# A change to a kernel

A Trainium2 kernel in raw Bass. Each change is traced through the code before it is run; then its result is given, and at the end why.

## The inputs

From the reference program:

~~~python
D_MODEL = 1024
BATCH = 1
SEQ = 1024
DEPTH = 1
CHUNK = 64
Q_BLOCK = 128
A_HEADS = 8
A_HEAD_DIM = 64
B_Q_HEADS = 16
B_KV_HEADS = 2
B_GROUP = B_Q_HEADS // B_KV_HEADS
B_HEAD_DIM = 64
WINDOW = 128
WINDOW_CHUNKS = WINDOW // CHUNK
NUM_BUCKETS = 32
MAX_DISTANCE = 128
TOTAL_HEADS = A_HEADS + B_Q_HEADS
D_FF = 4 * D_MODEL
DEEPNORM_ALPHA = (2 * DEPTH) ** 0.25
DEEPNORM_BETA = (8 * DEPTH) ** -0.25
LN_EPS = 1e-5
NEG_INF = -1e30
A_QK_WIDTH = A_HEADS * 2 * A_HEAD_DIM
A_V_WIDTH = A_HEADS * 2 * A_HEAD_DIM
B_Q_WIDTH = B_Q_HEADS * B_HEAD_DIM
B_KV_WIDTH = B_KV_HEADS * B_HEAD_DIM
IN_WIDTH = 2 * A_QK_WIDTH + A_V_WIDTH + B_Q_WIDTH + 2 * B_KV_WIDTH + 2 * D_MODEL
kernel_name = 'hybrid_diffattn_swa_sink_gated_deepnorm'
_drawn_inputs = setup_inputs
def setup_inputs(seed: int = 0) -> dict:
    key = jax.random.key(seed)
    ks = jax.random.split(key, 24)
    nrm = jax.random.normal
    f_in = D_MODEL ** -0.5
    col_scale = jnp.concatenate([
        jnp.ones((2 * A_QK_WIDTH,)), jnp.full((A_V_WIDTH,), DEEPNORM_BETA),
        jnp.ones((B_Q_WIDTH + B_KV_WIDTH,)), jnp.full((B_KV_WIDTH,), DEEPNORM_BETA),
        jnp.ones((2 * D_MODEL,))]) * f_in
    return {
        'x': nrm(ks[0], (BATCH, SEQ, D_MODEL)),
        'ln_in_g': 1.0 + 0.02 * nrm(ks[1], (D_MODEL,)),
        'ln_in_b': 0.02 * nrm(ks[2], (D_MODEL,)),
        'rel_bias': 0.5 * nrm(ks[3], (NUM_BUCKETS, TOTAL_HEADS)),
        'w_in': nrm(ks[4], (DEPTH, D_MODEL, IN_WIDTH)) * col_scale,
        'lambda_q1': 0.1 * nrm(ks[5], (DEPTH, A_HEAD_DIM)),
        'lambda_k1': 0.1 * nrm(ks[6], (DEPTH, A_HEAD_DIM)),
        'lambda_q2': 0.1 * nrm(ks[7], (DEPTH, A_HEAD_DIM)),
        'lambda_k2': 0.1 * nrm(ks[8], (DEPTH, A_HEAD_DIM)),
        'subln_g': 1.0 + 0.02 * nrm(ks[9], (DEPTH, 2 * A_HEAD_DIM)),
        'sinks': 0.5 * nrm(ks[10], (DEPTH, B_Q_HEADS)),
        'w_branch_a': nrm(ks[11], (DEPTH, A_V_WIDTH, D_MODEL)) * (DEEPNORM_BETA * A_V_WIDTH ** -0.5),
        'w_branch_b': nrm(ks[12], (DEPTH, B_Q_WIDTH, D_MODEL)) * (DEEPNORM_BETA * B_Q_WIDTH ** -0.5),
        'w_out': nrm(ks[13], (DEPTH, D_MODEL, D_MODEL)) * (DEEPNORM_BETA * f_in),
        'ln1_g': 1.0 + 0.02 * nrm(ks[14], (DEPTH, D_MODEL)),
        'ln1_b': 0.02 * nrm(ks[15], (DEPTH, D_MODEL)),
        'w_ff1': nrm(ks[16], (DEPTH, D_MODEL, D_FF)) * (DEEPNORM_BETA * f_in),
        'w_ff2': nrm(ks[17], (DEPTH, D_FF, D_MODEL)) * (DEEPNORM_BETA * D_FF ** -0.5),
        'ln2_g': 1.0 + 0.02 * nrm(ks[18], (DEPTH, D_MODEL)),
        'ln2_b': 0.02 * nrm(ks[19], (DEPTH, D_MODEL)),
    }
def setup_inputs(seed=0):
    import zlib
    import numpy as np
    out = dict(_drawn_inputs(seed))
    spreads = {}
    factors = {'lambda_q1': 200.0,
     'lambda_k1': 5.041,
     'lambda_q2': 7.362,
     'lambda_k2': 8.0,
     'subln_g': 26.971,
     'sinks': 200.0,
     'w_branch_b': 14.882,
     'ln1_g': 7.881,
     'ln1_b': 7.885,
     'ln2_g': 24.738,
     'ln2_b': 24.024}
    for name, (base, spread) in spreads.items():
        noise = np.random.default_rng([zlib.crc32(name.encode()), seed]).standard_normal(out[name].shape)
        drawn = base * np.exp(spread * noise) if base else spread * noise
        out[name] = __import__('jax').numpy.asarray(drawn.astype(out[name].dtype))
    for name, factor in factors.items():
        out[name] = (out[name] * factor).astype(out[name].dtype)
    return out
~~~

## The kernel

This version passes the check below. Parts that the changes do not touch are left out, as marked.

~~~python
import math
from contextlib import ExitStack
import numpy as np
import concourse.bass as bass
from concourse import mybir
F32 = mybir.dt.float32
F32R = mybir.dt.float32r
ALU = mybir.AluOpType
ACT = mybir.ActivationFunctionType
P = 128
SEQ = 1024
DM = 1024
KT = DM // P
NT = SEQ // P
HALF = 512
# ... lines 16 to 21 left out
D_FF = 4 * DM
FF_STEPS = D_FF // (2 * P)
ALPHA = 2.0 ** 0.25
# ... lines 25 to 30 left out
Q_A, K_A, V_A, Q_B, K_B, V_B, G_A, G_B = 0, 1024, 2048, 3072, 4096, 4224, 4352, 5376
TILES = ([(k, h) for h in range(A_HEADS) for k in ("qa", "ka", "va")]
# ... lines 33 to 35 left out
TILE = {t: n for n, t in enumerate(TILES)}
FF0 = TILE[("ff", 0)]
# ... lines 38 to 55 left out
MLP_FREED = freed(False, 2 * FF0 - 1)
BATCHES = []
for _h in range(A_HEADS):
    for _i in range(NT):
        if _i > 0:
            BATCHES += [("pa", _h, _i - 1, b) for b in range(1 + (_i - 1) // 4)]
        elif _h > 0:
# ... lines 63 to 67 left out
BATCHES += [("pb", s, b) for s in range(B_STEPS) for b in range(2 if s % NT else 1)]
BATCHES += [(kind, t, b) for kind in ("ya", "h1") for t in range(NT) for b in range(2)]
BATCH = {b: n for n, b in enumerate(BATCHES)}
SCORES = [("a", h, i, m, c) for h in range(A_HEADS) for i in range(NT) for c in range(1 + i // 4) for m in range(2)]
# ... lines 72 to 77 stand in the diff
    o_spill = nc.dram_tensor("o_spill", (SEQ, DM), F32, kind="Internal").ap()
    mix_spill = nc.dram_tensor("mix_spill", (KT, P, SEQ), F32, kind="Internal").ap()
    bias_line = nc.dram_tensor("bias_line", (A_HEADS + B_HEADS, LINE), F32, kind="Internal").ap()
    bias_rows = nc.dram_tensor("bias_rows", (A_HEADS + B_HEADS, P, LINE), F32, kind="Internal").ap()
    with ExitStack() as ctx:
        def sb(name, shape, dt=F32):
            return ctx.enter_context(nc.sbuf_tensor(name, shape, dt))
        def sem(name):
            return ctx.enter_context(nc.semaphore(name))
        y_at = -(-nc.sbuf_base // 32) * 32
        y = [sb("y_hi", [P, KT, SEQ], F32R), sb("y_lo", [P, KT, SEQ], F32R)]
        aux = [nc.alloc_sbuf_tensor_at(f"aux{i}", [P, 2, SEQ], F32, offset=y_at + (i * KT + 6) * SEQ * 4) for i in range(2)]
        hT = [sb("hT_hi", [P, KT, SEQ], F32R), sb("hT_lo", [P, KT, SEQ], F32R)]
        p_more = nc.alloc_sbuf_tensor_at("p_more", [P, 2, SEQ], F32R, offset=y_at + 4 * KT * SEQ * 4)
        res = sb("res", [P, NT, DM])
        mix = sb("mix", [P, 4, SEQ])
        w_raw = sb("w_raw", [P, KT, P])
        w = [sb("w_hi", [P, 2, KT, P], F32R), sb("w_lo", [P, 2, KT, P], F32R)]
        o_buf = sb("o_buf", [P, DM])
        bias_b_buf = sb("bias_b_buf", [P, DM])
# ... lines 98 to 109 left out
        s_b = mix[:, 0:2, :].rearrange("p s k -> p (s k)")[:, 0:1568].rearrange("p (s c k) -> p s c k", s=2, c=4)
        p_b = mix[:, 2:4, 0:768]
        o_sum = o_buf[:, 0:512].rearrange("p (s e) -> p s e", s=2)
        o_rows = o_buf[:, 512:1024].rearrange("p (s e) -> p s e", s=4)
        s_a = mix[:, 0:4, :].rearrange("p (s m) k -> p s m k", m=2)
# ... lines 115 to 117 left out
        ln_mid = [mix[:, 0, :], mix[:, 1, :]]
        line_sb = mix[0:A_HEADS + B_HEADS, 2, 0:LINE]
        gb_rows = mix[0:2 * KT, 2, HALF:HALF + P]
        gb_cols = small[:, 224:224 + 2 * KT]
        h_full = mix[:, 0:2, :].rearrange("p s (j q) -> p (s j) q", j=2)
        onehot = mix[0:BUCKETS, 3, 0:LINE]
# ... lines 124 to 133 stand in the diff
        lam_e = small[:, 4:8]
        sink = small[:, 8:24]
        mean_var = small[:, 240:248]
        rstd = small[:, 252:256]
# ... lines 138 to 143 left out
        neg_mean = small[:, 248:252]
        sink_b, neg_sink = (small[:, 160 + 16 * n:176 + 16 * n].rearrange("p (g c) -> p g c", c=4) for n in range(2))
        mx4, neg_max4, sums4, inv4 = (small[:, 192 + 8 * n:200 + 8 * n].rearrange("p (s c) -> p s c", s=2) for n in range(4))
        sq_sum = small[:, 72:136].rearrange("p (t h) -> p t h", h=A_HEADS)
        std = small[:, 256:260]
# ... lines 149 to 154 stand in the diff
        gb_turned = sem("gb_turned")
        h_turned = sem("h_turned")
        h_hi = sem("h_hi")
        h_full_done = sem("h_full_done")
# ... lines 159 to 164 left out
        raw_loaded = sem("raw_loaded")
        w_hi_done = sem("w_hi_done")
        w_lo_done = sem("w_lo_done")
        gemm_done = sem("gemm_done")
        freed_act = sem("freed_act")
        freed_dve = sem("freed_dve")
# ... lines 171 to 173 left out
        tr_lo = sem("tr_lo")
# ... lines 175 to 193 left out
        ln_centred = sem("ln_centred")
        ln_gain = sem("ln_gain")
        ln_done = sem("ln_done")
# ... lines 197 to 211 left out
        res_loaded = [sem(f"res_loaded{t}") for t in range(NT)]
        wo_loaded = [sem(f"wo_loaded{t}") for t in range(KT)]
        wo_hi = sem("wo_hi")
        wo_lo = [sem("wo_lo_pool"), sem("wo_lo_dve")]
# ... lines 216 to 225 stand in the diff
        lam_dve = sem("lam_dve")
        eps_ready = sem("eps_ready")
        dve_chain = sem("dve_chain")
        stored = sem("stored")
        y_norm = sem("y_norm")
        sq_done = sem("sq_done")
        mean_ready = sem("mean_ready")
        block = ctx.enter_context(nc.Block())
# ... lines 234 to 236 left out
        def w_source(kind, n):
            cols = {"qa": Q_A, "ka": K_A, "va": V_A, "kb": K_B, "vb": V_B, "ga": G_A, "gb": G_B}
            if kind == "qb":
                src = w_in[0].rearrange("(t p) c -> p t c", p=P)
                return [(w_raw[:, :, g * HD:(g + 1) * HD],
                         src[:, :, Q_B + (n + 8 * g) * HD:Q_B + (n + 8 * g + 1) * HD]) for g in range(2)]
            if kind == "mb":
                return [(w_raw[g * HD:(g + 1) * HD, :, :],
                         w_branch_b[0, g * HALF:(g + 1) * HALF, n * P:(n + 1) * P].rearrange("(t p) c -> p t c", p=HD))
                        for g in range(2)]
            if kind in cols:
                src = w_in[0, :, cols[kind] + n * P:cols[kind] + (n + 1) * P]
            elif kind == "ma":
                src = w_branch_a[0, :, n * P:(n + 1) * P]
            else:
                src = w_ff1[0, :, n * P:(n + 1) * P]
            src = src.rearrange("(t p) c -> p t c", p=P)
            return [(w_raw[:, g * 4:g * 4 + 4, :], src[:, g * 4:g * 4 + 4, :]) for g in range(2)]
        def row(a):
# ... lines 256 to 294 left out
        def _(sp):
# ... lines 296 to 342 left out
            for n in range(2, FF0):
# ... lines 344 to 361 left out
                if n >= 3 and TILES[n - 3][0] == "mb":
# ... lines 363 to 368 left out
                    sp.dma_start(res[:, c, :], o_spill[c * P:(c + 1) * P, :]).then_inc(o_loaded[c], 16)
                if kind == "ga" and i >= 4:
                    sp.wait_ge(mix_stored[i - 4], 32)
                    sp.dma_start(mix[:, i - 4, :], mix_spill[i - 4]).then_inc(mix_loaded[i - 4], 16)
                if n >= 3 and TILES[n - 3][0] == "ma" and TILES[n - 3][1] < 4:
                    c = TILES[n - 3][1]
                    sp.wait_ge(mixed, 2 * (c + 1))
                    sp.dma_start(mix[:, c, :], mix_spill[c + 4]).then_inc(mix_loaded[c], 16)
                if kind == "ma" and i == 0:
                    sp.wait_ge(scores_read, SCORE[("b", B_STEPS // NT - 1, NT - 1, 1, 0)] + 1)
                    constants(ln_in_loaded, (ln_in[0], row(ln_in_g)), (ln_in[1], row(ln_in_b)))
                if kind == "ma" and i == KT - 1:
                    load_weights(n + 1)
                    for t in range(NT):
# ... lines 383 to 386 left out
                        sp.dma_start(mix[:, t % 4, :], w_out[0, t * P:(t + 1) * P, :]).then_inc(wo_loaded[t], 16)
# ... lines 388 to 391 left out
                    for n in (4, 5):
                        sp.wait_ge(*wo_split(n))
                    sp.dma_start(ln_mid[0], row(ln1_g)).then_inc(late_loaded, 16)
# ... lines 395 to 424 stand in the diff
            for c in range(4):
                sp.wait_ge(mix_stored[c], 32)
        @block.tensor
        def _(pe):
            def three(bank, lhs, rhs, start, stop):
                pe.matmul(bank, lhs[0], rhs[0], start=start, stop=False)
                pe.matmul(bank, lhs[0], rhs[1], start=False, stop=False)
                return pe.matmul(bank, lhs[1], rhs[0], start=False, stop=stop)
            def group(n, half, kts=range(KT)):
                g = POS[(n, half)]
                if kts[0] == 0:
                    pe.wait_ge(w_lo_done, n + 1)
                    if g >= 2:
                        act = TILES[ORDER[g - 2][0]][0] in FREED_BY_ACT
                        pe.wait_ge(freed_act if act else freed_dve, freed(act, g - 2))
                right = y if TILES[n][0] in ("ma", "mb") else hT
                for t in kts:
                    mm = three(GEMM[g % 2][:, :], [a[:, n % 2, t, :] for a in w],
                               [a[:, t, half * HALF:(half + 1) * HALF] for a in right], t == 0, t == KT - 1)
                if kts[-1] == KT - 1:
                    mm.then_inc(gemm_done, 1)
            def transposes(batch):
                n = BATCH[batch]
                if n >= 2:
                    pe.wait_ge(tr_lo, n - 1)
                for at, src in probs_tiles(batch):
                    mm = pe.transpose(TR[n % 2][:, at * P:(at + 1) * P], src, ident[:, :])
                mm.then_inc(tr_done, 1)
            def scores(units, k_slot, pieces):
                if units[1] >= 3:
                    pe.wait_ge(scores_read, units[1] - 2)
                for queries, keys, at in pieces:
                    for left, right in ((0, 0), (0, 1), (1, 0)):
                        for m in range(2):
                            rows = slice(m * HD, (m + 1) * HD)
                            mm = pe.matmul(SC[units[m] % 3][:, at:at + keys.stop - keys.start], queries[left][rows],
# ... lines 461 to 597 left out
            for n in range(KT):
                pe.wait_ge(merged_lo, 2 * n + 2)
                pe.wait_ge(*wo_split(n))
                for g in range(4):
                    t, half = g // 2, g % 2
                    mm = three(RING[g][:, :], [a[:, n, t * P:(t + 1) * P] for a in hT],
                               [a[:, n, half * HALF:(half + 1) * HALF] for a in y], n == 0, n == KT - 1)
                    if n == KT - 1:
                        mm.then_inc(ring_done, 1)
            def h1_transposed(t):
                pe.wait_ge(ln_done, NT + t + 1)
                for b in range(2):
                    transposes(("h1", t, b))
            ring = 4
            for t in range(2, NT):
                for half in range(2):
                    pe.wait_ge(ring_read, ring - 3)
                    for n in range(KT):
                        mm = three(RING[ring % 4][:, :], [a[:, n, t * P:(t + 1) * P] for a in hT],
                                   [a[:, n, half * HALF:(half + 1) * HALF] for a in y], n == 0, n == KT - 1)
                    mm.then_inc(ring_done, 1)
                    ring += 1
# ... lines 620 to 661 stand in the diff
            def split_weights(upto):
                while splits[0] <= min(upto, len(TILES) - 1):
                    n = splits[0]
                    act.wait_ge(raw_loaded, 32 * (n + 1))
                    if n >= 2:
                        act.wait_ge(gemm_done, LAST[n - 2] + 1)
                    act.activation(w[0][:, n % 2], w_raw[:, :, :], ACT.Copy).then_inc(w_hi_done, 1)
                    splits[0] += 1
            def batch_hi(batch, scale=1.0):
                act.wait_ge(tr_done, BATCH[batch] + 1)
                for dst, src in batch_views(batch, 0):
                    ins = act.activation(dst, src, ACT.Copy, scale=scale)
                ins.then_inc(tr_hi, 1)
            def group_hi(n, half):
                kind, h = TILES[n]
                g = POS[(n, half)]
                act.wait_ge(gemm_done, g + 1)
                cols = slice(half * HALF, (half + 1) * HALF)
                src = GEMM[g % 2][:, :]
                if kind == "qa":
                    act.activation(q[0][:, h % 2, cols], src, ACT.Copy, scale=SCALE).then_inc(qk_hi, 1)
                elif kind == "qb":
                    act.activation(q_b[0][:, half, h % 2, :], src, ACT.Copy, scale=SCALE).then_inc(qk_hi, 1)
                elif kind in ("ka", "kb"):
                    act.activation(k[0][:, h % 2, cols], src, ACT.Copy).then_inc(qk_hi, 1)
                elif kind in ("va", "vb"):
                    act.activation(vT[:, cols], src, ACT.Copy).then_inc(freed_act, 1)
                else:
                    act.activation(res[:, h, cols], src, ACT.Sigmoid).then_inc(freed_act, 1)
            def deviation(n):
                act.wait_ge(var_ready, n + 1)
                act.activation(std[:, n % 4:n % 4 + 1], mean_var[:, 2 * (n % 4) + 1:2 * (n % 4) + 2], ACT.Sqrt, bias=eps).then_inc(std_done, 1)
            def normed(t):
                s = t % 4
                act.wait_ge(rstd_ready, t + 1)
                act.activation(res[:, t, :], res[:, t, :], ACT.Identity, bias=neg_mean[:, s:s + 1], scale=rstd[:, s:s + 1]).then_inc(ln_done, 1)
            def tokens_hi(n):
                act.wait_ge(h_full_done, n + 1)
                act.activation(hT[0][:, n % KT, n // KT * HALF:(n // KT + 1) * HALF], h_full[:, n % 4, :], ACT.Copy).then_inc(h_hi, 1)
# ... lines 701 to 709 stand in the diff
            for t in range(4):
                deviation(t)
                if t:
                    normed(t - 1)
            normed(3)
            split_weights(0)
            for n in range(KT):
# ... lines 717 to 721 left out
                if n == 3:
                    act.wait_ge(line_done, 1)
                    act.activation(line_sb, SC[0][0:A_HEADS + B_HEADS, 0:LINE], ACT.Copy).then_inc(line_sb_done, 1)
# ... lines 725 to 744 left out
            def out_rows(n, h, i):
# ... lines 746 to 752 left out
                act.activation(unused[:, :], o_sum[:, n % 2, 0:P], ACT.Square, scale=inv[:, i % 4, 0:1],
                               accum_out=sq_sum[:, i, h:h + 1]).then_inc(sq_done, 1)
# ... lines 755 to 843 left out
            for kind in ("b", "a"):
                for c in range(KT):
# ... lines 846 to 856 left out
                    if kind == "a":
                        act.wait_ge(tr_lo, BATCH[("ya", c, 1)] + 1)
# ... lines 859 to 863 left out
                if kind == "b":
                    act.wait_ge(sq_done, A_HEADS * NT)
                    act.activation(sq_sum[:, :, :], sq_sum[:, :, :], ACT.Sqrt, bias=eps, scale=1.0 / P).then_inc(y_norm, 1)
                for c in range(KT):
                    split_weights(TILE[("m" + kind, c)] + 1)
                    if kind == "a":
                        for half in range(2):
                            if c == KT - 1 and half:
                                act.wait_ge(gemm_done, 2 * TILE[("ma", KT - 1)] + 2)
                                out_hi(0)
                            act.wait_ge(mixed, 2 * c + half + 1)
                            cols = slice(half * HALF, (half + 1) * HALF)
                            act.activation(hT[0][:, c, cols], res[:, c, cols], ACT.Copy).then_inc(merged_hi, 1)
            for n in range(1, KT):
                out_hi(n)
            for t in range(NT):
                deviation(NT + t)
                if t >= 1:
                    for b in range(2):
# ... lines 883 to 909 stand in the diff
        def _(pool):
            splits = [0]
            def split_weights(upto):
                while splits[0] <= min(upto, len(TILES) - 1):
                    n = splits[0]
                    pool.wait_ge(w_hi_done, n + 1)
                    for at in range(0, KT, 2):
                        ins = pool.tensor_tensor(w[1][:, n % 2, at:at + 2], w_raw[:, at:at + 2, :], w[0][:, n % 2, at:at + 2].bitcast(F32), ALU.subtract)
                    ins.then_inc(w_lo_done, 1)
                    splits[0] += 1
            def gain(g, t):
                pool.tensor_tensor(res[:, t, :], res[:, t, :], g, ALU.mult).then_inc(ln_gain, 1)
            def bias_a_rest(h):
                slot = h % 2
                pool.wait_ge(bias_loaded[slot], 16 * (h // 2 + 1))
                pool.tensor_copy(bias_a[:, slot, 0:SEQ - 2 * P], bias_a[:, slot, SEQ - 2 * P:SEQ - 2 * P + 1].broadcast_to([P, SEQ - 2 * P])).then_inc(bias_ready, 1)
            pool.memset(eps, EPS).then_inc(eps_ready, 1)
            split_weights(0)
            for n in range(2 * KT):
                kt, cols = n % KT, slice(n // KT * HALF, (n // KT + 1) * HALF)
                pool.wait_ge(h_hi, n + 1)
                for at in range(0, HALF, HALF // 2):
                    half_cols = slice(cols.start + at, cols.start + at + HALF // 2)
                    ins = pool.tensor_tensor(hT[1][:, kt, half_cols], h_full[:, n % 4, at:at + HALF // 2], hT[0][:, kt, half_cols].bitcast(F32), ALU.subtract)
                ins.then_inc(h_lo, 1)
# ... lines 935 to 970 left out
            def rows_in(t):
                pool.wait_ge(res_loaded[t], 16)
                for at in range(0, DM, HALF):
                    ins = pool.tensor_tensor(res[:, t, at:at + HALF], res[:, t, at:at + HALF], ln_in[0][:, at:at + HALF], ALU.mult)
                ins.then_inc(h_gained, 1)
                pool.wait_ge(h_gained, t + 1)
                for at in range(0, DM, HALF):
                    ins = pool.tensor_tensor(res[:, t, at:at + HALF], res[:, t, at:at + HALF], ln_in[1][:, at:at + HALF], ALU.add)
                ins.then_inc(h_rows, 1)
            pool.wait_ge(ln_in_loaded, 32)
            for n in WO_POOL:
                pool.wait_ge(wo_hi, n + 1)
                for at in range(0, DM, HALF):
                    ins = pool.tensor_tensor(y[1][:, n, at:at + HALF], mix[:, n % 4, at:at + HALF], y[0][:, n, at:at + HALF].bitcast(F32), ALU.subtract)
                ins.then_inc(wo_lo[0], 1)
# ... lines 986 to 1015 stand in the diff
            def link(ins):
                ticks[0] += 1
                ins.then_inc(dve_chain, 1)
                dve.wait_ge(dve_chain, ticks[0])
            def batch_lo(batch, scale=None):
                dve.wait_ge(tr_hi, BATCH[batch] + 1)
                for (dst, src), (hi, _) in zip(batch_views(batch, 1), batch_views(batch, 0)):
                    if scale is None:
                        ins = dve.tensor_tensor(dst, src, hi.bitcast(F32), ALU.subtract)
                    else:
                        ins = dve.scalar_tensor_tensor(dst, src, scale, hi.bitcast(F32), ALU.mult, ALU.subtract)
                ins.then_inc(tr_lo, 1)
            def qk_lo(n, half):
# ... lines 1029 to 1031 left out
                cols = slice(half * HALF, (half + 1) * HALF)
                if kind == "qb":
                    hi, lo = (t[:, half, h % 2, :] for t in q_b)
                else:
                    hi, lo = (t[:, h % 2, cols] for t in (q if kind == "qa" else k))
                dve.scalar_tensor_tensor(lo, GEMM[g % 2][:, :], 1.0 if kind in ("ka", "kb") else SCALE, hi.bitcast(F32), ALU.mult, ALU.subtract).then_inc(freed_dve, 1)
            def moments(n, t):
                s = n % 4
                for half in range(2):
                    ins = dve.bn_stats(stats[:, 6 * half:6 * half + 6], res[:, t, half * HALF:(half + 1) * HALF])
# ... lines 1042 to 1057 left out
            def norm(n, t, shift):
                s = n % 4
                if n < 2 * NT:
                    dve.wait_ge(var_ready, n + 1)
                    dve.scalar_tensor_tensor(res[:, t, :], res[:, t, :], neg_mean[:, s:s + 1], ln_mid[0], ALU.add, ALU.mult).then_inc(ln_gain, 1)
                dve.wait_ge(std_done, n + 1)
                link(dve.reciprocal(rstd[:, s:s + 1], std[:, s:s + 1]))
                dve.wait_ge(ln_gain, n + 1 - NT)
                dve.scalar_tensor_tensor(res[:, t, :], res[:, t, :], rstd[:, s:s + 1], shift, ALU.mult, ALU.add).then_inc(ln_done, 1)
# ... lines 1067 to 1251 left out
            for c in range(KT):
                for half in range(2):
                    cols = slice(half * HALF, (half + 1) * HALF)
# ... lines 1255 to 1257 left out
                    dve.wait_ge(freed_dve, freed(False, 2 * TILE[("ma", c)] + half))
                    dve.tensor_tensor(res[:, c, cols], res[:, c, cols], mix[:, c % 4, cols], ALU.add).then_inc(mixed, 1)
                    if c or half:
                        merged_low(2 * c + half - 1)
            for n in range(KT):
                if n not in WO_POOL:
                    dve.wait_ge(wo_hi, n + 1)
                    dve.tensor_tensor(y[1][:, n, :], mix[:, n % 4, :], y[0][:, n, :].bitcast(F32), ALU.subtract).then_inc(wo_lo[1], 1)
# ... lines 1266 to 1268 left out
            for t in range(NT):
                dve.wait_ge(h_rows, t + 1)
                for half in range(2):
                    cols = slice(half * HALF, (half + 1) * HALF)
                    dve.wait_ge(ring_done, ring + 1)
                    dve.scalar_tensor_tensor(res[:, t, cols], res[:, t, cols], ALPHA, RING[ring % 4][:, :], ALU.mult, ALU.add).then_inc(ring_read, 1)
                    ring += 1
                dve.wait_ge(ring_read, ring)
# ... lines 1277 to 1279 left out
                norm(NT + t, t, ln_mid[1])
                if t >= 1:
                    for b in range(2):
# ... lines 1283 to 1330 stand in the diff
    rel = np.arange(LINE) - NEAR
    half, exact = BUCKETS // 2, BUCKETS // 4
    n = np.abs(rel)
# ... lines 1334 to 1337 left out
def kernel(**inputs):
# ... lines 1339 to 1349 left out
    args.append(nc.dram_tensor("out_0_dram", (1, SEQ, DM), _mybir.dt.float32, kind="ExternalOutput").ap())
# ... lines 1351 to 1353 left out
~~~

## The check

Each version is built for the chip and then run in the instruction-level simulator with its race detector on. The run must end, and the outputs must be finite and agree with the reference within bounds. A version can fail by a data race, a semaphore race, a deadlock, NaN or inf, wrong values, a read of memory that it has not written, or a refusal by the build. The simulator fills memory that was never written with NaN and refuses most reads of bytes that still belong to an earlier tile.

## Change 1, to the kernel above

~~~diff
--- before.py
+++ after.py
@@ -72,6 +72,14 @@
 SCORES += [("b", s // NT, s % NT, m, 0) for s in range(B_STEPS) for m in range(2)]
 SCORE = {s: n for n, s in enumerate(SCORES)}
 HALVES = [2, 1, 1, 1, 1, 2, 2, 2]
+FF_ORDER = [(0, 0), (0, 1), (1, 1), (1, 0)]
+U_SLOT = [0, 2, 3, 5]
+PRODUCTS, QUARTER = 7, 4
+PER_STEP = PRODUCTS * QUARTER
+RING0 = 2 * NT
+TAIL0 = RING0 + PER_STEP * (FF_STEPS - 1)
+TAIL = [4, 5, 6, 7, 0, 1, 2, 3]
+TAIL_W2 = [0, 1, 5, 6]
 def program(nc, x, ln_in_g, ln_in_b, rel_bias, w_in, lambda_q1, lambda_k1, lambda_q2, lambda_k2, subln_g, sinks,
             w_branch_a, w_branch_b, w_out, ln1_g, ln1_b, w_ff1, w_ff2, ln2_g, ln2_b, bucket_onehot, identity, out):
     x_spill = nc.dram_tensor("x_spill", (SEQ, DM), F32, kind="Internal").ap()
@@ -124,10 +132,19 @@
         table = mix[0:BUCKETS, 3, 512:512 + A_HEADS + B_HEADS]
         lam_rows = mix[:, 3, 600:600 + 4 * HD].rearrange("p (n d) -> p n d", n=4)
         ln_late = [o_buf[:, :], bias_b_buf[:, :]]
-        u = [t[:, 0:4, :].rearrange("p (s n) q -> p s n q", n=2) for t in y]
-        w2 = [t[:, 4:8, :].rearrange("p (s n) c -> p s n c", n=2) for t in y]
-        w2_raw = mix[:, 0:2, :]
-        u_full = mix[:, 2:4, :]
+        y_full = [nc.alloc_sbuf_tensor_at(f"y_full{i}", [P, KT, SEQ], F32, offset=y_at + i * KT * SEQ * 4) for i in range(2)]
+        (u, w2), (u_full, w2_full) = (
+            [[t[:, :, :].rearrange("p s k -> p (s k)")[:, at:at + PRODUCTS * HALF].rearrange("p (s q) -> p s q", s=PRODUCTS) for t in pair]
+             for at in (0, PRODUCTS * HALF)] for pair in (y, y_full))
+        u_full, w2_full = u_full[1], w2_full[1]
+        first_sum = [t[:, 7, :].rearrange("p (t c) -> p t c", t=2) for t in y_full]
+        sums_of = [[first_sum[t // 2][:, t % 2, :] for t in range(QUARTER)],
+                   [mix[:, 2 + t // 2, t % 2 * HALF:(t % 2 + 1) * HALF] for t in range(QUARTER)],
+                   [res[:, 4 + t, HALF:DM] for t in range(QUARTER)],
+                   [res[:, 4 + t, 0:HALF] for t in range(QUARTER)],
+                   [mix[:, t // 2, t % 2 * HALF:(t % 2 + 1) * HALF] for t in range(QUARTER)],
+                   [res[:, t, 0:HALF] for t in range(QUARTER)],
+                   [res[:, t, HALF:DM] for t in range(QUARTER)]]
         eps = small[:, 0:1]
         neg_lam = small[:, 1:2]
         sub_g = small[:, 2:3]
@@ -149,6 +166,7 @@
         banks = [ctx.enter_context(nc.psum_tensor(f"bank{i}", [P, HALF], F32)) for i in range(8)]
         GEMM, SC, TR, PV = banks[0:2], banks[2:5], banks[5:7], banks[7]
         RING = [banks[2], banks[3], banks[4], banks[7]]
+        RING6 = RING + [banks[5], banks[6]]
         ln_in_loaded = sem("ln_in_loaded")
         table_loaded = sem("table_loaded")
         gb_loaded = sem("gb_loaded")
@@ -216,10 +234,13 @@
         late_loaded = sem("late_loaded")
         ring_done = sem("ring_done")
         ring_read = sem("ring_read")
-        w2_loaded = sem("w2_loaded")
+        w2_loaded = [sem("w2_top_loaded"), sem("w2_bottom_loaded")]
+        w2_formed = sem("w2_formed")
         w2_hi = sem("w2_hi")
         w2_lo = sem("w2_lo")
         u_full_done = sem("u_full_done")
+        u_formed = sem("u_formed")
+        folded = sem("folded")
         u_hi = sem("u_hi")
         u_lo = sem("u_lo")
         lam_act = sem("lam_act")
@@ -395,30 +416,39 @@
                     sp.dma_start(ln_mid[1], row(ln1_b)).then_inc(late_loaded, 16)
             ff1 = w_ff1[0].rearrange("(t p) c -> p t c", p=P)
             ff2 = w_ff2[0].rearrange("(n p) c -> p n c", p=P)
-            def load_step(s, tiles=2):
-                row_tile, col = s * 2, [s * (2 * P) + (n + 1) * P for n in range(tiles)]
-                if not isinstance(s, int):
-                    row_tile, col = sp.snap(row_tile), [sp.snap(c) for c in col]
-                for n in range(tiles):
-                    sp.wait_ge(w_lo_done, s * 2 + (FF0 + n + 1))
-                    for g in range(2):
-                        sp.dma_start(w_raw[:, g * 4:g * 4 + 4, :], ff1[:, g * 4:g * 4 + 4, bass.ds(col[n], P)]).then_inc(raw_loaded, 16)
-                    if n == 0:
-                        if not isinstance(s, int) or s:
-                            sp.wait_ge(w2_lo, s)
-                        else:
-                            sp.wait_ge(ln_done, 2 * NT)
-                        sp.dma_start(w2_raw, ff2[:, bass.ds(row_tile, 2), :]).then_inc(w2_loaded, 16)
-            load_step(0)
+            def load_w2(s, row):
+                if row == 0:
+                    sp.wait_ge(ring_done, s * PER_STEP + (RING0 - PER_STEP + 2 * QUARTER) if not isinstance(s, int) or s else RING0)
+                else:
+                    sp.wait_ge(ring_done, s * PER_STEP + RING0)
+                at = s * 2 + row
+                src = ff2[:, bass.ds(at if isinstance(s, int) else sp.snap(at), 1), :]
+                sp.dma_start(w2_full[:, 5 * row:5 * row + 2, :], src.rearrange("p n (h c) -> p (n h) c", h=2)).then_inc(w2_loaded[row], 16)
+            def load_ff1(s, n):
+                sp.wait_ge(w_lo_done, s * 2 + (FF0 + n))
+                col = s * (2 * P) + n * P
+                col = col if isinstance(s, int) else sp.snap(col)
+                for g in range(2):
+                    sp.dma_start(w_raw[:, g * 4:g * 4 + 4, :], ff1[:, g * 4:g * 4 + 4, bass.ds(col, P)]).then_inc(raw_loaded, 16)
+            load_ff1(0, 1)
+            load_w2(0, 0)
+            load_w2(0, 1)
+            load_ff1(0, 2)
             sp.wait_ge(h_rows, NT)
+            sp.wait_ge(ln_done, 2 * NT)
             sp.dma_start(ln_late[0], row(ln2_g)).then_inc(late_loaded, 16)
             sp.dma_start(ln_late[1], row(ln2_b)).then_inc(late_loaded, 16)
             with sp.Fori(1, FF_STEPS - 1) as s:
-                load_step(s)
-            load_step(FF_STEPS - 1, tiles=1)
+                load_w2(s, 0)
+                load_ff1(s, 1)
+                load_w2(s, 1)
+                load_ff1(s, 2)
+            load_w2(FF_STEPS - 1, 0)
+            load_ff1(FF_STEPS - 1, 1)
+            load_w2(FF_STEPS - 1, 1)
             for t in range(NT):
                 sp.wait_ge(ln_done, 2 * NT + t + 1)
-                sp.dma_start(out[0, t * P:(t + 1) * P, :], res[:, t, :]).then_inc(stored, 16)
+                sp.dma_start(out[0, TAIL[t] * P:(TAIL[t] + 1) * P, :], res[:, TAIL[t], :]).then_inc(stored, 16)
             sp.wait_ge(stored, 16 * NT)
             sp.wait_ge(spilled, 16 * NT)
             sp.wait_ge(line_dram, 16)
@@ -620,42 +650,53 @@
                     if t == 2 and half == 0:
                         h1_transposed(0)
                 h1_transposed(t - 1)
-            def hidden(s, n, half):
+            def hidden(s, k):
+                n, half = FF_ORDER[k]
                 pe.wait_ge(w_lo_done, s * 2 + (FF0 + n + 1))
-                pe.wait_ge(freed_dve, s * 4 + (MLP_FREED + 2 * n + half - 1))
+                pe.wait_ge(freed_dve, s * 4 + (MLP_FREED + k - 1))
                 for t in range(KT):
-                    mm = three(GEMM[half][:, :], [a[:, n, t, :] for a in w],
+                    mm = three(GEMM[k % 2][:, :], [a[:, n, t, :] for a in w],
                                [a[:, t, half * HALF:(half + 1) * HALF] for a in hT], t == 0, t == KT - 1)
                 mm.then_inc(gemm_done, 1)
-            def result(s, slot):
-                pe.wait_ge(u_lo, s * 4)
-                pe.wait_ge(w2_lo, s)
+            def result(s):
+                for i in range(PRODUCTS):
+                    pe.wait_ge(w2_lo, s * PRODUCTS + (i + 1))
+                    pe.wait_ge(u_lo, s * PRODUCTS + (i + 1))
+                    for t in range(QUARTER):
+                        j = i * QUARTER + t
+                        pe.wait_ge(ring_read, s * PER_STEP + (RING0 + max(j - 5, 0)))
+                        three(RING6[j % 6][:, :], [a[:, i, t * P:(t + 1) * P] for a in u],
+                              [a[:, i, :] for a in w2], True, True).then_inc(ring_done, 1)
+            def last_result():
+                s = FF_STEPS - 1
+                pe.wait_ge(w2_lo, s * PRODUCTS + 4)
                 for g in range(2 * NT):
-                    t, half = g // 2, g % 2
-                    pe.wait_ge(ring_read, s * 2 * NT + (g - 3))
+                    t, half = TAIL[g // 2], g % 2
+                    if g % NT == 0:
+                        pe.wait_ge(u_lo, s * PRODUCTS + 3 + g // NT)
+                    pe.wait_ge(ring_read, TAIL0 + max(g - 3, 0))
+                    left = [U_SLOT[k] for k in ((0, 3) if t < 4 else (1, 2))]
                     for n in range(2):
-                        mm = three(RING[g % 4][:, :], [a[:, slot, n, t * P:(t + 1) * P] for a in u],
-                                   [a[:, slot, n, half * HALF:(half + 1) * HALF] for a in w2], n == 0, n == 1)
+                        mm = three(RING[g % 4][:, :], [a[:, left[n], t % 4 * P:(t % 4 + 1) * P] for a in u],
+                                   [a[:, 5 * n + half, :] for a in w2], n == 0, n == 1)
                     mm.then_inc(ring_done, 1)
-            for n in range(2):
-                for half in range(2):
-                    if n == 0 and half == 1:
-                        pe.wait_ge(ln_done, 2 * NT)
-                        for b in range(2):
-                            transposes(("h1", NT - 1, b))
-                    if n == 0:
-                        pe.wait_ge(tr_lo, BATCH[("h1", 4 * half + 3, 1)] + 1)
-                    hidden(0, n, half)
-            def pe_step(s, slot):
-                for n in range(2):
-                    for half in range(2):
-                        hidden(s, n, half)
-                result(s, 1 - slot)
-            pe_step(1, 1)
-            with pe.Fori(1, FF_STEPS // 2) as pair:
-                for slot in range(2):
-                    pe_step(pair * 2 + slot, slot)
-            result(FF_STEPS, 1)
+            for piece in range(4):
+                n, half = FF_ORDER[piece]
+                if piece == 1:
+                    pe.wait_ge(ln_done, 2 * NT)
+                    for b in range(2):
+                        transposes(("h1", NT - 1, b))
+                if n == 0:
+                    pe.wait_ge(tr_lo, BATCH[("h1", 4 * half + 3, 1)] + 1)
+                hidden(0, piece)
+            result(0)
+            with pe.Fori(1, FF_STEPS - 1) as s:
+                for piece in range(4):
+                    hidden(s, piece)
+                result(s)
+            for piece in range(4):
+                hidden(FF_STEPS - 1, piece)
+            last_result()
         @block.scalar
         def _(act):
             splits = [0]
@@ -701,9 +742,9 @@
             def centre_last(t):
                 n = 2 * NT + t
                 act.wait_ge(mean_ready, t + 1)
-                act.activation(res[:, t, :], res[:, t, :], ACT.Identity, bias=neg_mean[:, n % 4:n % 4 + 1]).then_inc(ln_centred, 1)
+                act.activation(res[:, TAIL[t], :], res[:, TAIL[t], :], ACT.Identity, bias=neg_mean[:, n % 4:n % 4 + 1]).then_inc(ln_centred, 1)
                 act.wait_ge(ln_centred, t + 1)
-                act.activation(mix[:, 2, :], res[:, t, :], ACT.Square, accum_out=mean_var[:, 2 * (n % 4) + 1:2 * (n % 4) + 2]).then_inc(sq_done, 1)
+                act.activation(mix[:, 2, :], res[:, TAIL[t], :], ACT.Square, accum_out=mean_var[:, 2 * (n % 4) + 1:2 * (n % 4) + 2]).then_inc(sq_done, 1)
                 act.wait_ge(sq_done, A_HEADS * NT + t + 1)
                 act.activation(std[:, n % 4:n % 4 + 1], mean_var[:, 2 * (n % 4) + 1:2 * (n % 4) + 2], ACT.Sqrt, bias=eps, scale=1.0 / DM).then_inc(std_done, 1)
             act.wait_ge(eps_ready, 1)
@@ -883,27 +924,39 @@
                         batch_hi(("h1", t - 1, b))
             for b in range(2):
                 batch_hi(("h1", NT - 1, b))
-            def act_step(s, slot, split=(0, 1)):
-                for n in range(2):
-                    if n in split:
-                        act.wait_ge(gemm_done, s * 4 + 2 * (FF0 + n))
-                        act.wait_ge(raw_loaded, s * 64 + 32 * (FF0 + n + 2))
-                        act.activation(w[0][:, 1 - n], w_raw[:, :, :], ACT.Copy).then_inc(w_hi_done, 1)
-                    if n == 0:
-                        act.wait_ge(ring_done, max(s, 1) * 2 * NT if isinstance(s, int) else s * 2 * NT)
-                        act.wait_ge(w2_loaded, s * 16 + 16)
-                        act.activation(w2[0][:, slot], w2_raw, ACT.Copy).then_inc(w2_hi, 1)
-                    for half in range(2):
-                        act.wait_ge(u_full_done, s * 4 + (2 * n + half + 1))
-                        cols = slice(half * HALF, (half + 1) * HALF)
-                        act.activation(u[0][:, slot, n, cols], u_full[:, n, cols], ACT.Copy).then_inc(u_hi, 1)
-            act_step(0, 0)
-            act_step(1, 1)
-            with act.Fori(1, FF_STEPS // 2 - 1) as pair:
-                for slot in range(2):
-                    act_step(pair * 2 + slot, slot)
-            act_step(FF_STEPS - 2, 0)
-            act_step(FF_STEPS - 1, 1, split=(0,))
+            def ff1_hi(s, n):
+                act.wait_ge(gemm_done, s * 4 + (2 * FF0 + 2 * n - 2))
+                act.wait_ge(raw_loaded, s * 64 + 32 * (FF0 + n + 1))
+                act.activation(w[0][:, n % 2], w_raw[:, :, :], ACT.Copy).then_inc(w_hi_done, 1)
+            def w2_high(slot):
+                act.activation(w2[0][:, slot, :], w2_full[:, slot, :], ACT.Copy).then_inc(w2_hi, 1)
+            def u_high(slot):
+                act.activation(u[0][:, slot, :], u_full[:, slot, :], ACT.Copy).then_inc(u_hi, 1)
+            ff1_hi(0, 1)
+            with act.Fori(0, FF_STEPS - 1) as s:
+                act.wait_ge(w2_formed, s * 4 + 1)
+                w2_high(0)
+                act.wait_ge(w2_formed, s * 4 + 4)
+                for slot in range(1, PRODUCTS):
+                    w2_high(slot)
+                act.wait_ge(u_formed, s * 4 + 1)
+                for slot in (0, 1):
+                    u_high(slot)
+                act.wait_ge(u_formed, s * 4 + 3)
+                for slot in (2, 3, 4):
+                    u_high(slot)
+                ff1_hi(s, 2)
+                act.wait_ge(u_formed, s * 4 + 4)
+                for slot in (5, 6):
+                    u_high(slot)
+                ff1_hi(s, 3)
+            last = FF_STEPS - 1
+            for slot in TAIL_W2:
+                act.wait_ge(w2_loaded[slot // 5], 16 * FF_STEPS)
+                w2_high(slot)
+            for piece in range(4):
+                act.wait_ge(u_full_done, 4 * last + piece + 1)
+                u_high(U_SLOT[piece])
             for t in range(NT):
                 centre_last(t)
         @block.gpsimd
@@ -986,30 +1039,42 @@
                 rows_in(WO_POOL.index(n))
             for t in range(len(WO_POOL), NT):
                 rows_in(t)
-            def pool_step(s, slot, split=(0, 1)):
-                for n in range(2):
-                    if n in split:
-                        pool.wait_ge(w_hi_done, s * 2 + (FF0 + n + 2))
-                        pool.tensor_tensor(w[1][:, 1 - n], w_raw[:, :, :], w[0][:, 1 - n].bitcast(F32), ALU.subtract).then_inc(w_lo_done, 1)
-                    if n == 0:
-                        pool.wait_ge(w2_hi, s + 1)
-                        pool.tensor_tensor(w2[1][:, slot], w2_raw, w2[0][:, slot].bitcast(F32), ALU.subtract).then_inc(w2_lo, 1)
-                    for half in range(2):
-                        pool.wait_ge(u_hi, s * 4 + (2 * n + half + 1))
-                        cols = slice(half * HALF, (half + 1) * HALF)
-                        pool.tensor_tensor(u[1][:, slot, n, cols], u_full[:, n, cols], u[0][:, slot, n, cols].bitcast(F32),
-                                           ALU.subtract).then_inc(u_lo, 1)
-            pool_step(0, 0)
-            pool_step(1, 1)
-            with pool.Fori(1, FF_STEPS // 2 - 1) as pair:
-                for slot in range(2):
-                    pool_step(pair * 2 + slot, slot)
-            pool_step(FF_STEPS - 2, 0)
-            pool_step(FF_STEPS - 1, 1, split=(0,))
+            def ff1_lo(s, n):
+                pool.wait_ge(w_hi_done, s * 2 + (FF0 + n + 1))
+                pool.tensor_tensor(w[1][:, n % 2], w_raw[:, :, :], w[0][:, n % 2].bitcast(F32), ALU.subtract).then_inc(w_lo_done, 1)
+            def w2_low(s, n, slot):
+                pool.wait_ge(w2_hi, s * PRODUCTS + (n + 1))
+                pool.tensor_tensor(w2[1][:, slot, :], w2_full[:, slot, :], w2[0][:, slot, :].bitcast(F32), ALU.subtract).then_inc(w2_lo, 1)
+            def u_low(s, n, slot):
+                pool.wait_ge(u_hi, s * PRODUCTS + (n + 1))
+                pool.tensor_tensor(u[1][:, slot, :], u_full[:, slot, :], u[0][:, slot, :].bitcast(F32), ALU.subtract).then_inc(u_lo, 1)
+            ff1_lo(0, 1)
+            with pool.Fori(0, FF_STEPS - 1) as s:
+                for slot in range(PRODUCTS):
+                    w2_low(s, slot, slot)
+                u_low(s, 0, 0)
+                pool.wait_ge(u_formed, s * 4 + 3)
+                for slot in (1, 2, 3):
+                    u_low(s, slot, slot)
+                ff1_lo(s, 2)
+                pool.wait_ge(u_formed, s * 4 + 4)
+                for slot in (4, 5, 6):
+                    u_low(s, slot, slot)
+                ff1_lo(s, 3)
+            last = FF_STEPS - 1
+            pool.wait_ge(ring_read, TAIL0)
+            for n in range(2):
+                w2_low(last, n, TAIL_W2[n])
+            for n in range(2):
+                pool.tensor_tensor(res[:, 2 * n:2 * n + 2, 0:HALF], res[:, 2 * n:2 * n + 2, 0:HALF], first_sum[n], ALU.add).then_inc(folded, 1)
+            for n in range(2, 4):
+                w2_low(last, n, TAIL_W2[n])
+            for piece in range(4):
+                u_low(last, piece, U_SLOT[piece])
             pool.wait_ge(late_loaded, 64)
             for t in range(NT):
                 pool.wait_ge(std_done, 2 * NT + t + 1)
-                gain(ln_late[0], t)
+                gain(ln_late[0], TAIL[t])
         @block.vector
         def _(dve):
             ticks = [0]
@@ -1283,48 +1348,92 @@
                         batch_lo(("h1", t - 1, b))
             for b in range(2):
                 batch_lo(("h1", NT - 1, b))
-            def square(s, n, half):
-                cols = slice(half * HALF, (half + 1) * HALF)
-                k = 2 * n + half
+            def square(s, k):
                 dve.wait_ge(gemm_done, s * 4 + (2 * FF0 + k + 1))
-                if not isinstance(s, int) or s:
-                    dve.wait_ge(u_lo, s * 4 + (k - 3))
-                dve.tensor_scalar(u_full[:, n, cols], GEMM[half][:, :], 0.0, None, ALU.max).then_inc(freed_dve, 1)
+                block = u_full[:, U_SLOT[k], :]
+                dve.tensor_scalar(block, GEMM[k % 2][:, :], 0.0, None, ALU.max).then_inc(freed_dve, 1)
                 dve.wait_ge(freed_dve, s * 4 + (MLP_FREED + k + 1))
-                dve.tensor_tensor(u_full[:, n, cols], u_full[:, n, cols], u_full[:, n, cols], ALU.mult).then_inc(u_full_done, 1)
+                dve.tensor_tensor(block, block, block, ALU.mult).then_inc(u_full_done, 1)
+            def form(blocks, dst, a, op, b, signal):
+                dve.tensor_tensor(blocks[:, dst, :], blocks[:, a, :], blocks[:, b, :], op).then_inc(signal, 1)
             def dve_step(s):
-                for n in range(2):
-                    for half in range(2):
-                        square(s, n, half)
-                for g in range(2 * NT):
-                    t, cols = g // 2, slice(g % 2 * HALF, (g % 2 + 1) * HALF)
-                    dve.wait_ge(ring_done, s * 2 * NT + (g + 1))
-                    if isinstance(s, int) and s == 1:
-                        ins = dve.scalar_tensor_tensor(res[:, t, cols], res[:, t, cols], ALPHA, RING[g % 4][:, :], ALU.mult, ALU.add)
+                dve.wait_ge(w2_loaded[0], s * 16 + 16)
+                form(w2_full, 2, 1, ALU.subtract, 0, w2_formed)
+                square(s, 0)
+                dve.wait_ge(w2_loaded[1], s * 16 + 16)
+                dve.wait_ge(w2_formed, s * 4 + 1)
+                form(w2_full, 4, 6, ALU.subtract, 2, w2_formed)
+                dve.wait_ge(w2_formed, s * 4 + 2)
+                form(w2_full, 3, 5, ALU.subtract, 4, w2_formed)
+                form(w2_full, 1, 6, ALU.subtract, 1, w2_formed)
+                square(s, 1)
+                dve.wait_ge(u_full_done, s * 4 + 2)
+                form(u_full, 1, 0, ALU.subtract, 2, u_formed)
+                if isinstance(s, int):
+                    for t in range(0, QUARTER, 2):
+                        dve.tensor_tensor(res[:, t:t + 2, HALF:DM], res[:, t:t + 2, HALF:DM], res[:, 4 + t:6 + t, HALF:DM], ALU.subtract)
+                square(s, 2)
+                dve.wait_ge(u_formed, s * 4 + 1)
+                dve.wait_ge(u_full_done, s * 4 + 3)
+                form(u_full, 4, 3, ALU.subtract, 1, u_formed)
+                form(u_full, 2, 2, ALU.add, 3, u_formed)
+                square(s, 3)
+                dve.wait_ge(u_full_done, s * 4 + 4)
+                form(u_full, 6, 5, ALU.subtract, 4, u_formed)
+                for j in range(PER_STEP):
+                    i, total = j // QUARTER, sums_of[j // QUARTER][j % QUARTER]
+                    dve.wait_ge(ring_done, s * PER_STEP + (RING0 + j + 1))
+                    bank = RING6[j % 6][:, :]
+                    if not isinstance(s, int):
+                        ins = dve.tensor_tensor(total, total, bank, ALU.add)
+                    elif i in (0, 1, 4):
+                        ins = dve.tensor_copy(total, bank)
                     else:
-                        ins = dve.tensor_tensor(res[:, t, cols], res[:, t, cols], RING[g % 4][:, :], ALU.add)
+                        ins = dve.scalar_tensor_tensor(total, total, ALPHA, bank, ALU.mult, ALU.add)
                     ins.then_inc(ring_read, 1)
+            dve_step(0)
+            with dve.Fori(1, FF_STEPS - 1) as s:
+                dve_step(s)
+            def fold(a, b):
+                return dve.tensor_tensor(a, a, b, ALU.add)
+            p6, p7 = ([mix[:, at + n, :].rearrange("p (t c) -> p t c", t=2) for n in range(2)] for at in (0, 2))
+            right, low_left, low_right = ([res[:, at + 2 * n:at + 2 * n + 2, cols] for n in range(2)]
+                                          for at, cols in ((0, slice(HALF, DM)), (4, slice(0, HALF)), (4, slice(HALF, DM))))
+            dve.wait_ge(ring_read, TAIL0)
             for n in range(2):
-                for half in range(2):
-                    square(0, n, half)
-            dve_step(1)
-            with dve.Fori(1, FF_STEPS // 2) as pair:
-                for slot in range(2):
-                    dve_step(pair * 2 + slot)
+                ins = fold(p6[n], first_sum[n])
+            link(ins)
+            square(FF_STEPS - 1, 0)
+            for n in range(2):
+                fold(p7[n], p6[n])
+            for n in range(2):
+                ins = fold(right[n], low_right[n])
+            link(ins)
+            square(FF_STEPS - 1, 1)
+            for n in range(2):
+                fold(low_left[n], p7[n])
+            square(FF_STEPS - 1, 2)
+            for n in range(2):
+                fold(low_right[n], p7[n])
+            for n in range(2):
+                ins = fold(right[n], p6[n])
+            link(ins)
+            square(FF_STEPS - 1, 3)
+            dve.wait_ge(folded, 2)
             for t in range(NT + 2):
                 if t < NT:
                     for half in range(2):
                         cols, g = slice(half * HALF, (half + 1) * HALF), 2 * t + half
-                        dve.wait_ge(ring_done, 2 * NT * FF_STEPS + g + 1)
-                        dve.tensor_tensor_reduce(out=res[:, t, cols], in0=res[:, t, cols], in1=RING[g % 4][:, :], scale=1.0, scalar=0.0,
+                        dve.wait_ge(ring_done, TAIL0 + g + 1)
+                        dve.tensor_tensor_reduce(out=res[:, TAIL[t], cols], in0=res[:, TAIL[t], cols], in1=RING[g % 4][:, :], scale=1.0, scalar=0.0,
                                                  op0=ALU.add, op1=ALU.add, accum_out=stats[:, half:half + 1]).then_inc(ring_read, 1)
-                    dve.wait_ge(ring_read, 2 * NT * FF_STEPS + 2 * t + 2)
+                    dve.wait_ge(ring_read, TAIL0 + 2 * t + 2)
                     link(dve.tensor_tensor(stats[:, 2:3], stats[:, 0:1], stats[:, 1:2], ALU.add))
                     dve.tensor_scalar(neg_mean[:, t % 4:t % 4 + 1], stats[:, 2:3], -1.0 / DM, None, ALU.mult).then_inc(mean_ready, 1)
                 if t == 2:
                     dve.wait_ge(late_loaded, 64)
                 if t >= 2:
-                    norm(2 * NT + t - 2, t - 2, ln_late[1])
+                    norm(2 * NT + t - 2, TAIL[t - 2], ln_late[1])
 _INS = ['x', 'ln_in_g', 'ln_in_b', 'rel_bias', 'w_in', 'lambda_q1', 'lambda_k1', 'lambda_q2', 'lambda_k2', 'subln_g',
         'sinks', 'w_branch_a', 'w_branch_b', 'w_out', 'ln1_g', 'ln1_b', 'w_ff1', 'w_ff2', 'ln2_g', 'ln2_b']
 def bucket_table():
~~~

### Trace

1. Hunks in order.
- Constants: `FF_ORDER`, `U_SLOT`, 7 products of 4 tiles, `PER_STEP` = 28, `RING0` = 16, `TAIL0` = 16 + 28·15 = 436.
- Buffers: `u`, `w2`, `u_full`, `w2_full`, `first_sum` over the `y` bytes; `sums_of` over `y_full` slot 7, `mix` and `res`.
- `RING6` adds banks 5 and 6.
- Semaphores: `w2_loaded` pair, `w2_formed`, `u_formed`, `folded`.
- SP: new weight loads and output order.
- PE: `hidden(s, k)`, `result`, `last_result`.
- ACT, Pool: per-slot high and low parts.
- DVE: block forms, 28 accumulations, folds, permuted tail.

2. Layout. 7·512 = 3584 elements, so `u` is 0..3583 and `w2` 3584..7167 of each `y` tensor. Slot 7 is 7168..8191, which is `first_sum`, so these are disjoint. `y_full[1]` sits at `y_at + KT*SEQ*4`, the place `aux1` already assumes for `y_lo`. Thus `u_full` shares bytes with `u[1]`, and Pool's `u_low` subtracts in place with equal in and out patterns. The danger is a full block still needed after Pool overwrites it; steps 5 and 6 follow that.

3. Algebra. Token blocks: slots 0, 2, 3, 5 are A11, A21, A22, A12. The forms give slot 1 = A11−A21, slot 4 = A22−A11+A21, slot 2 = A21+A22, slot 6 = A12−slot 4. Weights: 0, 1, 5, 6 are B11, B12, B21, B22; then 2 = B12−B11, 4 = B22−B12+B11, 3 = B21−slot 4, 1 = B22−B12. C11 = p0+p5. C12 = p0+p4+p2+p6. C21 = p0+p4+p1+p3. C22 = p0+p4+p1+p2. These are Winograd's seven products with correct signs.
The folds: `p6` += `first_sum`; `p7` += `p6`; `right` += `low_right` before `low_right` receives `p7`, then += `p6`; Pool adds `first_sum` to the top left. `right` thereby gains ALPHA·h of the low right, which the step 0 subtraction of `res[4+t]` removed in advance. The result is exact algebra.

4. Are the `y` bytes free for step 0? `load_w2(0, 0)`: the conditional covers the whole expression, so it waits `ring_done` ≥ 16, the end of the projection. Row 1 also waits 16. DVE's first form waits `w2_loaded[0]` ≥ 16, so its `y` writes follow too. For s = 1, row 0 waits 28−4 = 24 = 16+8, products 0 and 1 of step 0, the only readers of slots 0 and 1. Row 1 waits 44, all of step 0. For s = 15 the values are 416 and 436. The two rows use separate semaphores, so no load fills the other's count.

5. Does Pool overwrite `w2_full` too soon? ACT copies slot 0 after `w2_formed` 4s+1, when slot 2 = 1−0 has completed; slot 0 has no later form. Slots 1..6 wait for 4s+4, all four forms. Pool waits `w2_hi` 7s+n+1. Closed. Slots 2..6 against the previous step's matmuls: DVE has waited for all 28 `ring_done` of step s−1 before any new form.

6. The same for `u_full`. Slot 0 is last read by the form of slot 1 (`u_formed` 4s+1), and ACT waits for that. Slot 1 is read by slot 4's form, and slot 3 by slots 4 and 2; Pool waits `u_formed` 4s+3 before slots 1, 2, 3. Slot 4 is read by slot 6's form; Pool waits 4s+4 before slots 4, 5, 6. ACT's early copies only read the full block. Is slot 4 complete when DVE reads it for slot 6? DVE waits `u_full_done` 4s+4, raised by a later instruction of its own queue; the Trainium skill's TensorE page describes DVE as strict FIFO. Closed.

7. First-layer weights. `ff1_hi(0,1)` waits `gemm_done` 2·FF0 and `raw_loaded` 32(FF0+2), as the removed code did. n = 2 waits 2·FF0+2, n = 3 waits 2·FF0+4; slots are 1, 0, 1. SP loads 2+28+1 = 31 tiles, ACT splits 1+30 = 31, and Pool the same. The last column is 15·256+128 = 3968, ending at 4096. SP waits `w_lo_done` before refilling `w_raw`.

8. Could SP and PE block each other? ACT's `ff1_hi(s,3)` needs the load behind `load_w2(s+1,0)`, which needs eight ring tiles of step s. Those need `w2_lo` and `u_lo` up to 7s+2, and Pool produces them before `ff1_lo(s,2)`. PE's four hidden pieces need weights split in the previous step. DVE reaches the accumulation once piece 3 is squared. `load_ff1(s,2)` waits only for `ff1_lo(s-1,3)`. There is no cycle.

9. Banks. Tile j uses `RING6[j % 6]` and waits `ring_read` 28s+16+max(j−5,0): j = 6 waits for one read, j = 27 for 22, covering j = 21. Banks 5 and 6 held transposes; piece 1 waits `tr_lo` for the last `h1` batch, so both engines have finished. The tail has four banks: g = 4 waits 437. `hidden` waits `MLP_FREED + k − 1`, which is square k−2 on the same bank. Each product has one start and one stop over K = 128.

10. Sums at step 0. `mix[:,2:4]` is written at product 1 and `mix[:,0:2]` at product 4 by copy. `w_out` readers finished before the projection matmuls did, and `ln_mid` is read in the printed code by DVE's own earlier `norm`. Slot 7 is written first by `tensor_copy`, so no unwritten sum is read. The `res` subtraction follows `u_full_done` 2, which needs piece 1, which waited for all `h1` transposes. Later reads of a total are ordered by the PE exchange on `ring_read` and `ring_done`.

11. Last step. ACT waits `w2_loaded[slot // 5]` ≥ 256, giving rows 0, 0, 1, 1. PE waits `w2_lo` 109, then `u_lo` 108 for tokens 4..7 (slots 2 and 3) and 109 for 0..3 (slots 0 and 5). Both counters stand at 105 before. Weight slots `5*n + half` are 0, 1, 5, 6. DVE waits `folded` 2 before the tail. ACT's scratch write to `mix[:, 2]` follows `mean_ready`, after the linked folds. `TAIL` is applied alike in reduction, centring, gain, norm and store.

12. Operand legality. Pool touches SBUF only; each DVE accumulation has one PSUM input. The source of the w2 load merges a size-1 dim with a split one, `p n (h c) -> p (n h) c`. The shape is [128, 2, 512] and the steps are well defined since n has count 1. The Trainium skill does not say how the builder treats this merge; it is a residual risk. Register expressions with factors 7 and 28 are the same kind as the earlier ones.

13. Weighing: no race, stale read, cycle or sign error was found. The riskiest new access is Pool's in-place low part over `u_full`, closed by `pool.wait_ge(u_formed, s * 4 + 3)` and `s * 4 + 4`. The forecast is a pass, with the builder's view of the merged DMA source as the main doubt.

Verdict before the run: it passes the check (chance of passing: 80 in 100).

### Result

The version passed the check. It also gave the right result on a Trainium2 chip.

## Why change 1 passed

A near version failed with a semaphore race:

~~~text
SemaphoreRace: SP (I-425) increments semaphore 206:late_loaded from 32 to 48 and is not ordered after DVE (I-13867)'s wait for it >= 32, which can be met by SP (I-419) (incremented it to 16), SP (I-420) (incremented it to 32) and also by SP (I-420) (incremented it to 32) and this update: on hardware the wait may pass after either.
~~~

From that version to this one:

~~~diff
--- before.py
+++ after.py
@@ -432,10 +432,11 @@
                     sp.dma_start(w_raw[:, g * 4:g * 4 + 4, :], ff1[:, g * 4:g * 4 + 4, bass.ds(col, P)]).then_inc(raw_loaded, 16)
             load_ff1(0, 1)
-            sp.wait_ge(h_rows, NT)
-            sp.dma_start(ln_late[0], row(ln2_g)).then_inc(late_loaded, 16)
-            sp.dma_start(ln_late[1], row(ln2_b)).then_inc(late_loaded, 16)
             load_w2(0, 0)
             load_w2(0, 1)
             load_ff1(0, 2)
+            sp.wait_ge(h_rows, NT)
+            sp.wait_ge(ln_done, 2 * NT)
+            sp.dma_start(ln_late[0], row(ln2_g)).then_inc(late_loaded, 16)
+            sp.dma_start(ln_late[1], row(ln2_b)).then_inc(late_loaded, 16)
             with sp.Fori(1, FF_STEPS - 1) as s:
                 load_w2(s, 0)
~~~

All four late loads raise one semaphore: `ln_mid[0]` and `ln_mid[1]` bring `late_loaded` to 32, and the two `ln_late` loads bring it to 64. DVE waits for 32 before it uses `ln_mid`. That wait is in left-out lines, but the message names it.

The rule comes from the message: an increment that can also meet an earlier wait must be ordered after that wait, or after the increments that the wait counted. The DMA skill page gives the chip's reason: DMAs sharing a semaphore post partial counts, so 32 may be reached before both `ln_mid` rows have landed.

The near version issued the `ln_late` loads after only `sp.wait_ge(h_rows, NT)`. Pool raises `h_rows`, and that says nothing about DVE's wait or about the completion of the two `ln_mid` loads. Hence SP I-425, raising 32 to 48, was ordered neither after DVE I-13867 nor after the increments that it counted.

Here `sp.wait_ge(ln_done, 2 * NT)` stands before those loads. ACT gives the first 8 counts, and DVE's `norm(NT + t, t, ln_mid[1])` gives the next 8, so 16 means DVE has finished with `ln_mid` and passed its wait. The removed `load_step(0)` held the same wait before its `w2_raw` load, ahead of the `ln_late` loads. The loads also moved behind `load_w2`; whether that move alone would suffice is not run.

The trace in hindsight. The forecast was right, but no step examined `late_loaded`, the semaphore on which the near version failed. Steps 4 to 6 and 9 close the buffer and bank risks; their counts recompute (24, 44, 416, 436, 437).

Step 4, "the only readers of slots 0 and 1": false. The form of weight slot 2, `w2_high` and `w2_low` read them too; all finish before product 1 through `w2_lo`.

Step 8, "`load_ff1(s,2)` waits only for `ff1_lo(s-1,3)`": false. It is also queued behind `load_w2(s, 1)`, which waits for `ring_done` 28s+16. That is the end of step s−1, so no cycle arises.

The run settles step 12's doubt about the merged DMA source. Step 10 rested partly on left-out readers of `mix`.

To carry over. When a change removes or moves DMA loads that share a counting semaphore with earlier loads, check that the issuing queue still waits for proof that every consumer has passed its wait for the lower count, or that the earlier loads have completed. A wait raised by another engine that depends on neither that consumer nor those loads is not such proof.
